# A change to a kernel

A Trainium2 kernel in raw Bass. Each change is traced through the code before it is run; then its result is given, and at the end why.

## The inputs

From the reference program:

~~~python
D_MODEL = 1024
BATCH = 1
SEQ = 512
DEPTH = 1
DEC_BATCH = 8
DEC_SEQ = 1
PAST_LEN = 1024
PAGE_SIZE = 128
MIX_WIDTH = D_MODEL
H_M = 4
MIX_M = MIX_WIDTH // 2
DH_M = MIX_M // H_M
H_A = 4
MIX_A = MIX_WIDTH - MIX_M
DH_A = MIX_A // H_A
H_IDX = 4
D_IDX = 64
TOPK_MAX = 256
N_MEM = 256
H_C = 4
DH_C = D_MODEL // H_C
D_FF = ((8 * D_MODEL // 3 + 127) // 128) * 128
CONV_W = 3
CHUNK = 128
Q_BLOCK = 128
ROPE_THETA = 10000.0
EPS = 1e-6
N_IN = 4 * MIX_M + 2 * H_M + 3 * MIX_A + H_IDX * D_IDX + D_IDX + H_IDX
kernel_name = 'hymba_mlstm_dsa_memxattn_convffn_step'
~~~

The reference program's inputs, by name, type and shape:

~~~text
x_prompt: float32 [1, 512, 1024]
x_sample: float32 [8, 1, 1024]
mem_prompt: float32 [1, 256, 1024]
cache_k: float32 [1, 80, 128, 4, 128]
cache_v: float32 [1, 80, 128, 4, 128]
cache_idx_k: float32 [1, 80, 128, 64]
cache_mem_k: float32 [1, 8, 256, 4, 256]
cache_mem_v: float32 [1, 8, 256, 4, 256]
state_mlstm_c: float32 [1, 8, 4, 128, 128]
state_mlstm_n: float32 [1, 8, 4, 128]
state_mlstm_m: float32 [1, 8, 4]
state_conv: float32 [1, 8, 2, 5632]
page_table: int32 [8, 8]
norm_mix: float32 [1, 1024]
w_in: float32 [1, 1024, 3916]
b_if: float32 [1, 8]
mlstm_norm: float32 [1, 512]
q_norm: float32 [1, 128]
k_norm: float32 [1, 128]
w_out: float32 [1, 1024, 1024]
norm_cross: float32 [1, 1024]
norm_mem: float32 [1, 1024]
w_cq: float32 [1, 1024, 1024]
w_ck: float32 [1, 1024, 1024]
w_cv: float32 [1, 1024, 1024]
w_co: float32 [1, 1024, 1024]
cq_norm: float32 [1, 256]
ck_norm: float32 [1, 256]
norm_ffn: float32 [1, 1024]
w_up: float32 [1, 1024, 5632]
conv_w: float32 [1, 3, 5632]
conv_b: float32 [1, 5632]
w_down: float32 [1, 2816, 1024]
~~~

## The kernel

This version passes the check below. Parts that the changes do not touch are left out, as marked.

~~~python
import numpy as np
from contextlib import ExitStack
import concourse.bass as bass
from concourse import mybir
F32 = mybir.dt.float32
F32R = mybir.dt.float32r
I32 = mybir.dt.int32
U32 = mybir.dt.uint32
ALU = mybir.AluOpType
ACT = mybir.ActivationFunctionType
AX = mybir.AxisListType.X
P = 128
D = 1024
KT = D // P
SEQ = 512
NTT = SEQ // P
B = 8
T = SEQ + B
HALF = T // 2
H = 4
DH = 128
MIX = H * DH
D_IDX = 64
N_MISC = H * D_IDX + D_IDX + H + 2 * H
# ... lines 25 to 27 left out
NPG = 8
PAST = NPG * PAGE
TOPK_P = 128
TOPK_S = 256
# ... lines 32 to 53 left out
def build(nc, A, O, last_stage=99):
    with ExitStack() as ctx:
# ... lines 56 to 71 left out
        ident = sb("ident", [P, P])
        ones = sb("ones", [P, P])
# ... lines 74 to 77 left out
        own = sb("own", [B, H, B])
# ... lines 79 to 92 left out
        ptw = sb("ptw", [B * NPG, 1], I32)
        pidx = sb("pidx", [B * NPG, 4], U32)
        ptr = sb("ptr", [B, NPG], I32)
        G_MIX, G_CROSS, G_MEM, G_FFN, G_CQ, G_ML, G_CB = 0, 8, 16, 24, 32, 34, 38
        R0 = cursor[0]
        def reg(name, shape, at, dt=F32):
            return nc.alloc_sbuf_tensor_at(name, shape, dt, offset=R0 + 4 * at)
# ... lines 100 to 113 left out
        srow = reg("srow", [2 * B, SEQ + 8], 32624)
        svals = reg("svals", [2 * B, 2, TOPK_S], 33144)
        sidx = reg("sidx", [2 * B, TOPK_S], 33656, U32)
        rowf = reg("rowf", [B, TOPK_S], 33912)
        maskf = reg("maskf", [B, TOPK_S], 34168)
# ... lines 119 to 125 stand in the diff
        mss = reg("mss", [P, 2], 34752)
        row_ss = tiny[:, 112:117]
        mem_in = reg("mem_in", [P, 2, D], 30048)
        mk_t = reg("mk_t", [P, 2, D], 16576)
        mv_t = reg("mv_t", [P, 2, D], 18656)
# ... lines 131 to 140 stand in the diff
        dv_junk = reg("dv_junk", [P, D], 13456)
        xs_n = reg("xs_n", [P, KT, B], 14496)
        z_i = reg("z_i", [P, 3, T], 4160)
        m_tok = reg("m_tok", [P, NTT, N_MISC], 5720)
        ms_tok = reg("ms_tok", [B, N_MISC], 7048)
        m_rot = reg("m_rot", [P, NTT, 3 * P], 8320)
        ms_rot = reg("ms_rot", [B, 3 * P], 9856)
        m_tmp = reg("m_tmp", [P, 2, 5 * D_IDX], 10240)
# ... lines 149 to 162 left out
        v_step, a_step = sem("v_step"), sem("a_step")
        bank_full = [sem(f"bank{b}_full") for b in range(4)]
        bank_read = [sem(f"bank{b}_read") for b in range(4)]
        BANKS = [TA, TB, XA, XB]
        filled, taken = [0] * 4, [0] * 4
        def pe_bank(pe, b):
            if filled[b]:
                pe.wait_ge(bank_read[b], filled[b])
            filled[b] += 1
            return BANKS[b]
        def rd_bank(eng, b):
            taken[b] += 1
            eng.wait_ge(bank_full[b], taken[b])
            return BANKS[b]
# ... lines 177 to 181 left out
        def S(ins, s=None):
            signal(nc.scalar, ins, a_step if s is None else s)
        def V(ins, s=None):
            signal(nc.vector, ins, v_step if s is None else s)
# ... lines 186 to 189 left out
        def pe_product(s, out, m, kt, hi, lo, first=True, last=True, k0=0, ks=None):
            for k in ks or range(kt):
                for j, (w, x) in enumerate(((whi, hi), (whi, lo), (wlo, hi))):
# ... lines 193 to 198 left out
        def pe_sumsq(pe, stage, k, squares, width):
            pe.wait_ge(sq_ready, KT * stage + k + 1)
            w = width // 2
            for half in range(2):
                bank = pe_bank(pe, half) if k == 0 else BANKS[half]
                ins = nc.tensor.matmul(bank[:, 0:w], ones[:], squares[:, k % 2, half * w:(half + 1) * w],
# ... lines 205 to 213 left out
        def vec_norm(dve, stage, src, r, g0, h, width, lo=None):
            hi, lo = (ahi, alo) if lo is None else lo
            dve.wait_ge(rstd_ready, stage + 1)
            for k in range(KT + 1):
# ... lines 218 to 220 left out
                    nc.vector.scalar_tensor_tensor(h[:, k % 2, 0:width], src[:, k, 0:width], gains[:, g0 + k:g0 + k + 1],
                                                   r[:, 0:width], ALU.mult, ALU.mult).then_inc(hs_ready, 1)
                if k:
# ... lines 224 to 232 stand in the diff
        for g, first in (("aq", 12), ("ak", 16)):
            for h in range(H):
                at(first + h, 0, f"turn:{g}{h}")
# ... lines 236 to 247 left out
        ROT = 5 * D_IDX
# ... lines 249 to 255 left out
            V(nc.vector.tensor_tensor(out[:, :, 0], t1[:, :, 0], t2[:, :, 0], ALU.subtract))
            return nc.vector.tensor_tensor(out[:, :, 1], t1[:, :, 1], t2[:, :, 1], ALU.add)
# ... lines 258 to 268 stand in the diff
        def pe_misc(pe):
            tile_ready(pe, "iq1")
            tile_ready(pe, "ikw")
            r = D_IDX + 3 * H
            for tt in range(NTT + 1):
                w = P if tt < NTT else B
                bank = pe_bank(pe, tt % 2)
                for f, rows in ((0, P), (1, P), (2, r)):
                    m = nc.tensor.transpose(bank[0:w, f * P:f * P + rows], z_i[0:rows, f, tt * P:tt * P + w],
                                            ident[0:rows, 0:rows])
                m.then_inc(bank_full[tt % 2], 1)
        def pe_idx_back(pe):
            pe.wait_ge(m_rot_ready, NTT + 1)
            for f in range(3):
                bank = pe_bank(pe, f % 2)
                for tt in range(NTT):
# ... lines 285 to 296 stand in the diff
            n = (qt + 1) * P
            for h in range(H):
                r = D_IDX * (h % 2)
                nc.tensor.matmul(pe_bank(pe, h % 2)[:, 0:n], iqT[r:r + D_IDX, h // 2, qt * P:(qt + 1) * P],
# ... lines 301 to 326 stand in the diff
        def pe_turn(pe, name):
            tile_ready(pe, name)
            n = TI[name]
            z = z_a[:, n - 3] if n < 15 else z_m[:, n - 15]
            if name[:2] != "mq":
                bank = pe_bank(pe, 0)
                for tt in range(NTT):
                    m = nc.tensor.transpose(bank[:, tt * P:(tt + 1) * P], z[:, tt * P:(tt + 1) * P], ident[:])
                m.then_inc(bank_full[0], 1)
            if name[:2] != "mv":
                i = 0 if name[:2] == "mk" else 1
                nc.tensor.transpose(pe_bank(pe, i)[0:B, 0:P], z[:, SEQ:T], ident[:]).then_inc(bank_full[i], 1)
        def pe_back(pe, g, h):
            j = H * g + h
            pe.wait_ge(rt_ready, j + 1)
            bank = pe_bank(pe, 0)
            for tt in range(NTT):
                m = nc.tensor.transpose(bank[:, tt * P:(tt + 1) * P], rt[:, j % 2, tt, :], ident[:])
            m.then_inc(bank_full[0], 1)
        def pe_back_s(pe, g):
            pe.wait_ge(rs_ready, g + 1)
            bank = pe_bank(pe, 1)
            src = sw if g == 0 else s_tok[:, 0, :]
            for h in range(H):
                m = nc.tensor.transpose(bank[:, h * B:(h + 1) * B], src[:, h * DH:(h + 1) * DH], ident[0:B, 0:B])
            m.then_inc(bank_full[1], 1)
        def act_misc(act):
            for tt in range(NTT + 1):
                bank = rd_bank(act, tt % 2)
                dst, w = (m_tok[:, tt, :], P) if tt < NTT else (ms_tok[:], B)
                S(nc.scalar.copy(dst, bank[0:w, 0:N_MISC]), bank_read[tt % 2])
            act.sem_inc(misc_tok, 1)
        def act_gates(act):
            act.wait_ge(gate_abs, 1)
            S(nc.scalar.activation(tiny[:, 0:20], tiny[:, 0:20], ACT.Exp))
            S(nc.scalar.activation(tiny[:, 0:20], tiny[:, 0:20], ACT.Ln, bias=ones[:, 0:1]), gate_ln)
        def act_idx_back(act):
            for f in range(3):
# ... lines 365 to 372 stand in the diff
        def act_idx_score(act, qt):
            n = (qt + 1) * P
            for h in range(H):
                j = 4 * (qt - 1) + h
                bank = rd_bank(act, h % 2)
                if j >= 2:
                    act.wait_ge(rl_used, j - 1)
# ... lines 380 to 399 stand in the diff
            act.wait_ge(sem_in, k)
            S(nc.scalar.activation(x, x, ACT.Ln, bias=epsc[0:x.shape[0]], scale=1.0 / n))
            S(nc.scalar.activation(x, x, ACT.Exp, scale=-0.5), sem_out)
        def act_turn(act, name):
            g, h = name[:2], int(name[2])
            if g in ("aq", "ak"):
                j = h + (H if g == "ak" else 0)
                if j:
                    act.wait_ge(rt_ready, j)
                if j == H:
                    act.wait_ge(rs_ready, 1)
            dst = {"aq": rw[:, 0], "ak": rw[:, 0], "av": av_tok[:, :, h * DH:(h + 1) * DH],
                   "mk": mk_tok[:, :, h * DH:(h + 1) * DH], "mv": mv_tok[:, :, h * DH:(h + 1) * DH]}.get(g)
            if dst is not None:
                bank = rd_bank(act, 0)
                if g in ("aq", "ak"):
                    S(nc.scalar.activation(rw[:, 1], bank[:].rearrange("p (t d) -> p t d", t=NTT), ACT.Square), head_sq)
# ... lines 417 to 422 left out
            if g in ("aq", "ak"):
                act.sem_inc(heads_turned, 1)
# ... lines 425 to 427 left out
        def act_norm_head(act, j):
            k = jn(j // H, j % H) + 1
            act_rms_small(act, tiny[:, 20:24], DH, head_ss, k, head_rstd)
        def act_back(act, g, h):
# ... lines 432 to 434 left out
            act.sem_inc(back_ready, 1)
# ... lines 436 to 443 left out
        def vec_misc(dve):
            v = nc.vector
            dve.wait_ge(misc_tok, 1)
            dve.wait_ge(consts_in, 16 * 18)
            for tt in range(NTT + 1):
                prompt = tt < NTT
                x, rot, w = (m_tok[:, tt], m_rot[:, tt], P) if prompt else (ms_tok[:], ms_rot[:], B)
                tab = rope_i[:, tt] if prompt else rope_is[:]
# ... lines 452 to 466 stand in the diff
            V(nc.vector.scalar_tensor_tensor(f, f, 0.0, tiny[:, 0:20].rearrange("p (t h) -> p t h", h=H), ALU.min,
                                             ALU.subtract))
        def vec_new_score(dve):
            v = nc.vector
            t = rw[0:B, 2].rearrange("b t d -> b (t d)")[:, 0:256]
            V(v.tensor_tensor(t.rearrange("b (h d) -> b h d", h=H), ms_rot[:, 0:256].rearrange("b (h d) -> b h d", h=H),
                              ms_rot[:, 256:320].unsqueeze(1).to_broadcast([B, H, D_IDX]), ALU.mult))
            V(v.tensor_reduce(tiny[0:B, 96:100], t.rearrange("b (h d) -> b h d", h=H), AX, ALU.add))
            V(v.scalar_tensor_tensor(tiny[0:B, 100:104], tiny[0:B, 96:100], 0.0, ms_tok[:, ROT:ROT + H], ALU.max, ALU.mult))
            V(v.tensor_reduce(tiny[0:B, 41:42], tiny[0:B, 100:104], AX, ALU.add))
# ... lines 477 to 480 left out
        def vec_idx_score(dve, qt):
# ... lines 482 to 484 left out
            for h in range(H):
                dve.wait_ge(rl_ready, 4 * (qt - 1) + h + 1)
                w = iw_tok[:, qt, h:h + 1]
                if h == 0:
                    V(v.tensor_scalar(acc, tk[:, 2 + h % 2, 0:n], w, None, ALU.mult), rl_used)
                else:
                    V(v.scalar_tensor_tensor(acc, tk[:, 2 + h % 2, 0:n], w, acc, ALU.mult, ALU.add), rl_used)
            V(v.tensor_tensor(acc[:, qt * P:n], acc[:, qt * P:n], negm[:], ALU.add))
        def vec_idx_sel(dve, qt):
            v = nc.vector
            n = (qt + 1) * P
            acc = tk[:, qt % 2, 0:n]
            take_rounds(acc, tiny[:, 24:32], TOPK_P // 8)
# ... lines 498 to 512 stand in the diff
            row = srow[:, 0:SEQ + 1]
            if rounds_done[0] == 0:
                dve.wait_ge(srow_ready, 1)
                V(v.memset(srow[0:B, SEQ:SEQ + 1], TAKEN))
            for r in range(rounds_done[0], rounds_done[0] + n):
                m8 = svals[:, 0, r * 8:(r + 1) * 8]
                V(v.max(m8, row))
                V(v.max_index(sidx[:, r * 8:(r + 1) * 8], m8, row))
                V(v.match_replace(row, m8, row, TAKEN))
            rounds_done[0] += n
        def pe_sidx_merge(pe):
            pe.wait_ge(halves_ready, 1)
            nc.tensor.matmul(pe_bank(pe, 2)[0:B, 0:2 * TOPK_S], ident[0:2 * B, B:2 * B],
                             svals[:].rearrange("b a k -> b (a k)"), start=True, stop=True).then_inc(bank_full[2], 1)
        def vec_sidx_halves(dve):
            vec_rounds(dve, TOPK_S // 8 - rounds_done[0])
            V(nc.vector.tensor_copy(svals[:, 1], sidx[:]), halves_ready)
        def vec_sidx_merge(dve):
            v = nc.vector
            b = srow[0:B, 0:2 * TOPK_S]
            V(v.tensor_copy(b, rd_bank(dve, 2)[0:B, 0:2 * TOPK_S]), bank_read[2])
            dve.wait_ge(sv_stored, 16)
            V(v.tensor_tensor(maskf[:], svals[0:B, 0], srow[0:B, 0:TOPK_S][:, ::-1], ALU.is_ge))
            V(v.tensor_scalar(b[:, TOPK_S:], b[:, TOPK_S:], float(SEQ), None, ALU.add))
            V(v.tensor_tensor(rowf[:], svals[0:B, 1], srow[0:B, TOPK_S:2 * TOPK_S][:, ::-1], ALU.subtract))
            V(v.tensor_tensor(rowf[:], rowf[:], maskf[:], ALU.mult))
            V(v.tensor_tensor(rowf[:], rowf[:], srow[0:B, TOPK_S:2 * TOPK_S][:, ::-1], ALU.add))
            V(v.tensor_reduce(tiny[0:B, 40:41], rowf[:], AX, ALU.max))
            V(v.tensor_scalar(tiny[0:B, 40:41], tiny[0:B, 40:41], float(PAST), NEG, ALU.is_lt, ALU.mult))
            V(v.tensor_scalar(maskf[:], rowf[:], float(PAST), NEG, ALU.is_ge, ALU.mult))
            V(v.tensor_scalar(rowf[:], rowf[:], float(PAST - 1), None, ALU.min))
        def vec_sidx_lookup(dve, p0, p1):
            v = nc.vector
            d, e = tiny[0:B, 48:56], tiny[0:B, 56:64]
            acc, passed = srow[0:B, 0:TOPK_S], srow[0:B, TOPK_S:2 * TOPK_S]
            if p0 == 1:
# ... lines 549 to 556 left out
            if p1 == NPG:
                V(v.tensor_copy(rowf[:], acc), rows_found)
        def vec_norm_rope(dve, x, t1, t2, out, gain, tab, rstd_col, ready_s, j, w):
            v = nc.vector
            dve.wait_ge(head_rstd, j + 1)
            V(v.tensor_tensor(x, x, rstd_col.unsqueeze(2).to_broadcast([w, 4, DH]), ALU.mult))
            V(v.tensor_tensor(x, x, gain[0:w].unsqueeze(1).to_broadcast([w, 4, DH]), ALU.mult))
            spl = lambda y: y.rearrange("p t (a d) -> p t a d", a=2)
            V(rope(spl(x), spl(t1), spl(t2), spl(out), tab[0], tab[1]), ready_s)
        def vec_head_sum(dve, g, h):
            dve.wait_ge(heads_turned, H * g + h + 1)
            V(nc.vector.tensor_reduce(tiny[:, 20:24], rw[:, 1], AX, ALU.add), head_ss)
        def vec_head(dve, g, h):
# ... lines 570 to 575 left out
            vec_norm_rope(dve, rw[:, 0], rw[:, 1], rw[:, 2], rt[:, j % 2], (qg, kg)[g], tab, tiny[:, 20:24], rt_ready,
                          jn(g, h), P)
        def vec_head_s(dve, g):
            x = (sw[:] if g == 0 else s_tok[:, 0, :]).rearrange("b (h d) -> b h d", h=H)
            V(nc.vector.tensor_tensor(rw[0:B, 1], x, x, ALU.mult))
            V(nc.vector.tensor_reduce(tiny[0:B, 20:24], rw[0:B, 1], AX, ALU.add), head_ss)
            tab = [rope_ms[:, a].unsqueeze(1).to_broadcast([B, 4, DH // 2]) for a in range(2)]
            vec_norm_rope(dve, x, rw[0:B, 1], rw[0:B, 2], x, (qg, kg)[g], tab, tiny[0:B, 20:24], rs_ready, jn(g, H), B)
        def jn(g, h):
            return (H + 1) * g + h
        def pe_hooks(pe, n, q):
            for step in HOOKS.get((n, q), ()):
                what, _, arg = step.partition(":")
                if what == "misc":
                    pe_misc(pe)
                elif what == "idx_back":
                    pe_idx_back(pe)
                elif what == "idx_score":
# ... lines 594 to 599 stand in the diff
                    pe_att(pe, int(arg))
                elif what == "ml_prep":
                    pe_ml_prep(pe)
                elif what == "turn":
                    pe_turn(pe, arg)
                elif what == "back":
                    pe_back(pe, ("aq", "ak").index(arg[:2]), int(arg[2]))
                elif what == "back_s":
                    pe_back_s(pe, ("aq", "ak").index(arg))
        def act_hooks(act, n, q):
            for step in HOOKS.get((n, q), ()):
                what, _, arg = step.partition(":")
                if what == "misc":
                    act_misc(act)
                    act_gates(act)
                elif what == "idx_back":
                    act_idx_back(act)
                elif what == "idx_score":
# ... lines 618 to 623 stand in the diff
                    act_att(act, int(arg))
                elif what == "ml_prep":
                    act_ml_prep(act)
                elif what == "turn":
                    act_turn(act, arg)
                elif what == "norm":
                    act_norm_head(act, H * ("aq", "ak").index(arg[:2]) + int(arg[2]))
                elif what == "back":
                    act_back(act, ("aq", "ak").index(arg[:2]), int(arg[2]))
                elif what == "head_s":
                    act_rms_small(act, tiny[0:B, 20:24], DH, head_ss, jn(("aq", "ak").index(arg), H) + 1, head_rstd)
                elif what == "back_s":
                    act_back_s(act, ("aq", "ak").index(arg))
        def vec_hooks(dve, n, q):
            for step in HOOKS.get((n, q), ()):
                what, _, arg = step.partition(":")
                if what == "misc":
                    vec_misc(dve)
                    vec_gates(dve)
# ... lines 643 to 650 stand in the diff
                    vec_att(dve, int(arg))
                elif what == "ml_prep":
                    vec_ml_prep(dve)
                elif what == "idx_sel":
                    vec_idx_sel(dve, int(arg))
                elif what == "turn" and arg[:2] in ("aq", "ak"):
                    vec_head_sum(dve, ("aq", "ak").index(arg[:2]), int(arg[2]))
                elif what == "norm":
                    vec_head(dve, ("aq", "ak").index(arg[:2]), int(arg[2]))
                elif what == "head_s":
                    vec_head_s(dve, ("aq", "ak").index(arg))
        def pool_hooks(pool, n):
            c = {2: 0, 8: 1, 10: 2, 12: 3}.get(n)
            if c is not None:
# ... lines 665 to 671 stand in the diff
         ya_ready, dn_ready, rden_ready, qkn_ready, ab_ready, arow_ready, mrow_ready, mb_ready, em_ready, md_ready, dd_ready, wd_ready, nd_done,
         wv_ready, h_ready, hsq_ready, hrs_ready, sig_exp, ym_ready, n_ready, qm_ready, cs_in, sc_in,
         y_hi, y_lo, sst_ready, sx_a, sx_b, shs_ready) = (sem(x) for x in (
# ... lines 675 to 701 left out
        def sp_weights(sp, t):
            s = t % 2
            w = A[("w_ck", "w_cv", "w_out")[t // 8]][0].rearrange("(k p) c -> p k c", p=P)
# ... lines 705 to 711 stand in the diff
                act.wait_ge(x_in_s, 16 * (NTT + 2))
            S(nc.scalar.activation(PJ[1], mem_in[:, t].rearrange("p (a b) -> p a b", a=2), ACT.Square, accum_out=mss[:, t:t + 1]))
            if t == 1:
# ... lines 715 to 720 left out
        def pe_mem_in(pe):
# ... lines 722 to 724 left out
            for k in range(KT):
                for mt in range(2):
                    m = nc.tensor.transpose(mem_area(k)[:, mt * P:(mt + 1) * P], mem_in[:, mt, k * P:(k + 1) * P], ident[:])
# ... lines 728 to 769 left out
        def pe_att(pe, i):
            if 0 <= i - 1 < N_ATT:
# ... lines 772 to 776 left out
                m.then_inc(bank_full[0], 1)
            if i < N_ATT:
# ... lines 779 to 781 left out
                nc.tensor.matmul(pe_bank(pe, 2 + i % 2)[:, 0:(qt + 1) * P], z_a[:, h, qt * P:(qt + 1) * P],
                                 z_a[:, H + h, 0:(qt + 1) * P], start=True, stop=True).then_inc(bank_full[2 + i % 2], 1)
# ... lines 784 to 792 left out
        def act_att(act, i):
            if 0 <= i - 1 < N_ATT:
# ... lines 795 to 800 left out
                act.sem_inc(p_turned, 1)
# ... lines 802 to 832 left out
        sp = reg("sp_row", [HB, 2 * P + 1], 24544)[:]
        def pe_satt_rows(pe):
            pe.wait_ge(rows_found, 1)
# ... lines 836 to 840 left out
            m.then_inc(bank_full[2], 1)
# ... lines 842 to 848 left out
        def pool_satt(pool):
            def gather(cache, b):
# ... lines 851 to 880 left out
        def vec_satt_k(dve, b):
# ... lines 882 to 885 left out
            dve.sem_inc(k_used, 2)
        def vec_satt_sum(dve, b):
# ... lines 888 to 891 left out
            dve.sem_inc(sx_a, 1)
        def pe_satt_soft(pe):
# ... lines 894 to 898 left out
            nc.tensor.matmul(bank[0:HB, 2 * P:2 * P + 1], own[:].rearrange("r h b -> r (h b)"), tiny[0:B, 40:41],
                             start=False, stop=True).then_inc(bank_full[2], 1)
        def pe_satt_turn(pe):
# ... lines 902 to 905 left out
            nc.tensor.matmul(bank[:, 2 * HB:3 * HB], aw[0:HB, 1, 0:P], ident[0:HB, 0:HB], start=True,
                             stop=True).then_inc(bank_full[3], 1)
# ... lines 908 to 910 left out
        def vec_satt_soft(dve):
# ... lines 912 to 920 left out
            dve.sem_inc(spT_ready, 1)
# ... lines 922 to 937 left out
        def act_satt_v(act):
            act.wait_ge(v_used, B)
            S(nc.scalar.copy(S64[:, 0:HB], BANKS[1][:, 0:HB]), bank_read[1])
            act.sem_inc(satt_act, 1)
# ... lines 942 to 961 left out
        def pe_ml_prep(pe):
# ... lines 963 to 967 left out
            m.then_inc(bank_full[2], 1)
            pe.wait_ge(ab_ready, 1)
            for i in range(2):
# ... lines 971 to 973 left out
                m.then_inc(bank_full[0], 1)
        def act_ml_prep(act):
            for i in range(2):
                S(nc.scalar.copy(rows[:, i], rd_bank(act, 0)[0:H, :]), bank_read[0])
            act.sem_inc(arow_ready, 1)
# ... lines 979 to 987 left out
        def pe_ml_rows(pe, h):
            pe.wait_ge(mrow_ready, 1)
            for i, r in enumerate((2, 1)):
                nc.tensor.matmul(pe_bank(pe, i)[:], rowsel[0:H, h, :], rows[:, r], start=True,
                                 stop=True).then_inc(bank_full[i], 1)
# ... lines 993 to 1001 left out
        def pe_ml_score(pe, h, st):
            n = SEQ - st * P
            nc.tensor.matmul(pe_bank(pe, 2 + st % 2)[:, 0:n], z_m[:, H + h, st * P:(st + 1) * P],
                             z_m[:, h, st * P:SEQ], start=True, stop=True).then_inc(bank_full[2 + st % 2], 1)
# ... lines 1006 to 1015 left out
        def pe_ml(pe, h):
# ... lines 1017 to 1032 left out
            m.then_inc(bank_full[0], 1)
# ... lines 1034 to 1037 left out
            m.then_inc(bank_full[1], 1)
# ... lines 1039 to 1042 left out
            nc.tensor.matmul(pe_bank(pe, 0)[:], ones[:], hsq[:], start=True, stop=True).then_inc(bank_full[0], 1)
        def act_ml_m(act):
            S(nc.scalar.copy(mb[:], rd_bank(act, 0)[:]), bank_read[0])
            act.sem_inc(mb_ready, 1)
        def act_ml_em(act):
            S(nc.scalar.activation(em[:], rd_bank(act, 1)[:], ACT.Exp, scale=-1.0), bank_read[1])
            act.sem_inc(em_ready, 1)
        def act_ml(act, h):
# ... lines 1051 to 1057 left out
            for st in range(NTT):
# ... lines 1059 to 1065 left out
                act.sem_inc(dd_ready, 1)
# ... lines 1067 to 1093 left out
        def vec_ml(dve, h):
# ... lines 1095 to 1097 left out
            for st in range(NTT):
# ... lines 1099 to 1102 left out
                dve.sem_inc(wd_ready, 1)
# ... lines 1104 to 1150 left out
        def pe_mls(pe):
            pe.wait_ge(qm_ready, 1)
            nc.tensor.matmul(pe_bank(pe, 2)[:, 0:4 * HB], ones[0:B, :], qm[:].rearrange("r q h b -> r (q h b)"),
                             start=True, stop=True).then_inc(bank_full[2], 1)
            for b in range(B):
                for i in range(2):
                    nc.tensor.matmul(pe_bank(pe, 2 + i)[:], rowsel[:, b, :], s_tok[:, 1 + i, :], start=True,
                                     stop=True).then_inc(bank_full[2 + i], 1)
# ... lines 1159 to 1163 left out
            nc.tensor.matmul(pe_bank(pe, 0)[:, 0:HB], ones[:], sx[:, 1], start=True, stop=True).then_inc(bank_full[0], 1)
# ... lines 1165 to 1245 left out
        def vec_key_norm(dve):
# ... lines 1247 to 1251 left out
            dve.sem_inc(mk_ready, 1)
# ... lines 1253 to 1285 left out
        def act_mixers(act):
# ... lines 1287 to 1311 left out
            act.sem_inc(mix_stored, 1)
# ... lines 1313 to 1320 left out
        def vec_mixers(dve):
# ... lines 1322 to 1339 left out
            dve.sem_inc(ya_ready, 1)
# ... lines 1341 to 1401 left out
        def sp_stream(sp, stage, start=0):
# ... lines 1403 to 1525 left out
        def pe_turn_in(pe, k0, k1):
            pe.wait_ge(x_in_s, 16 * (NTT + 1) + 16 * 6)
            if k0 == 0:
# ... lines 1529 to 1531 left out
                m.then_inc(bank_full[2], 1)
            for k in range(k0, k1):
# ... lines 1534 to 1536 left out
                m.then_inc(bank_full[3 - k % 2], 1)
# ... lines 1538 to 1544 left out
        def vec_mem_keys(dve, f0, f1):
            v = nc.vector
            for f in range(f0, f1):
                V(v.tensor_scalar(mkT[:, f], rd_bank(dve, 2 + f % 2)[:, 0:NMEM], gains[:, G_CQ + f % 2:G_CQ + f % 2 + 1], SCALE_C,
                                  ALU.mult, ALU.mult), bank_read[2 + f % 2])
                dve.sem_inc(kn_ready, 1)
        def pe_mem_keys(pe, f0, f1):
            pe.wait_ge(mk_ready, 1)
            for f in range(f0, f1):
# ... lines 1554 to 1556 left out
                m.then_inc(bank_full[2 + f % 2], 1)
# ... lines 1558 to 1639 left out
        def pe_sumsq_prompt(pe, f):
            pe.wait_ge(sq_ready, 2 * KT + f + 1)
            nc.tensor.matmul(XA, ones[:], sq2[:, f % 2, 0:SEQ], start=(f == 0), stop=(f == KT - 1)).then_inc(sq_used, 1)
# ... lines 1643 to 1734 left out
        def act_query_rstd(act, h):
# ... lines 1736 to 1740 left out
            act.sem_inc(rq_ready, 1)
# ... lines 1742 to 1852 left out
        def vec_sample_rows(dve, i):
# ... lines 1854 to 1858 left out
            dve.sem_inc(ta_read, 1)
        def vec_key_rows(dve, table, n):
            for use in table.get(n, []):
# ... lines 1862 to 1867 left out
                nc.vector.tensor_tensor(k, k, bank.unsqueeze(1).to_broadcast([P, 2, SEQ]), ALU.mult).then_inc(ta_read, 1)
# ... lines 1869 to 1980 left out
        def pool_key(pool, m):
# ... lines 1982 to 1985 left out
            nc.gpsimd.tensor_tensor(k[:], k[:], qb[:, m % 2].unsqueeze(1).to_broadcast([P, 2, D]), ALU.mult).then_inc(kq_ready, 1)
# ... lines 1987 to 2002 left out
        def vec_sample_soft(dve):
            v = nc.vector
            V(v.tensor_copy(xp[:], ta_got(dve, "soft")[0:HB, 0:NMEM]))
            dve.sem_inc(ta_read, 1)
            V(v.tensor_reduce(xc[0:HB, 8:9], xp[:], AX, ALU.max))
            V(v.tensor_scalar(xc[0:HB, 9:10], xc[0:HB, 8:9], -SCALE_C, None, ALU.mult))
            dve.sem_inc(so_dve, 1)
# ... lines 2010 to 2013 left out
            dve.sem_inc(so_dve, 1)
        def vec_sample_turn(dve):
# ... lines 2016 to 2019 left out
            dve.sem_inc(ta_read, 1)
            dve.sem_inc(so_dve, 1)
        def act_sample_soft(act):
            act.wait_ge(so_dve, SO_MAX)
            S(nc.scalar.activation(xp[:], xp[:], ACT.Exp, bias=xc[0:HB, 9:10], scale=SCALE_C, accum_out=xc[0:HB, 10:11]))
            act.sem_inc(so_act, 1)
# ... lines 2026 to 2036 left out
        def act_sample_v(act):
            act.wait_ge(xs_used, B)
            S(nc.scalar.copy(xO[:], TB))
            act.sem_inc(so_act, 1)
# ... lines 2041 to 2045 left out
        def vec_sample_out(dve):
# ... lines 2047 to 2054 left out
            dve.sem_inc(so_dve, 1)
# ... lines 2056 to 2073 left out
        def act_sample_co(act):
# ... lines 2075 to 2078 left out
            act.sem_inc(so_act, 1)
# ... lines 2080 to 2097 left out
        def pe_hist(pe):
            pe.wait_ge(hist_in, 16)
            pe.wait_ge(rstd_ready, 3)
            for i in range(2):
# ... lines 2102 to 2105 left out
                m.then_inc(bank_full[2 + i], 1)
        def taps(j):
            return cw[:, j].unsqueeze(2).to_broadcast([P, 2 * NFT, B])
        def vec_hist(dve):
# ... lines 2110 to 2120 left out
            dve.sem_inc(so_dve, 1)
# ... lines 2122 to 2158 left out
        def vec_up(dve):
# ... lines 2160 to 2171 left out
            def sample_conv(i0, i1):
# ... lines 2173 to 2177 left out
                dve.sem_inc(so_dve, 1)
# ... lines 2179 to 2198 left out
        def pe_last(pe):
            for i in range(2 * NFT // 4):
# ... lines 2201 to 2203 left out
                m.then_inc(bank_full[i % 2], 1)
# ... lines 2205 to 2241 left out
        def pe_out(pe):
            for o in range(2):
                pe.wait_ge(out_free[o], BASE["down"][o] + KT // 2)
            for k in range(KT):
# ... lines 2246 to 2248 left out
                m.then_inc(bank_full[k % 2], 1)
            for i in range(2):
# ... lines 2251 to 2253 left out
                m.then_inc(bank_full[2 + i], 1)
# ... lines 2255 to 2265 left out
        def vec_out(dve):
            for i in range(2):
                V(nc.vector.tensor_copy(ys_tok[:, i * SEQ:(i + 1) * SEQ], rd_bank(dve, 2 + i)[0:B, :]), bank_read[2 + i])
            dve.sem_inc(so_dve, 1)
# ... lines 2270 to 2334 left out
        def _(sp):
# ... lines 2336 to 2339 left out
            for n, (name, col) in enumerate(IN_TILES):
# ... lines 2341 to 2343 left out
                if name == "ikw":
                    w = C_IQ + H * D_IDX
                    sp.dma_start(raw[:, s, :, 0:D_IDX + H], w_in[:, :, w:w + D_IDX + H]).then_inc(consts_in, 16)
                    sp.dma_start(raw[:, s, :, D_IDX + H:D_IDX + 3 * H], w_in[:, :, C_G:C_G + 2 * H]).then_inc(consts_in, 16)
                    sp.wait_ge(consts_in, 16 * 20)
                    sp.sem_inc(raw_full[s], 16)
# ... lines 2350 to 2384 left out
        def _(act):
# ... lines 2386 to 2437 left out
            for n, (name, _) in enumerate(IN_TILES):
# ... lines 2439 to 2443 left out
                if n == 2:
                    dst, rows = z_i[0:D_IDX + 3 * H, 2], D_IDX + 3 * H
# ... lines 2446 to 2451 left out
        def _(dve):
# ... lines 2453 to 2456 left out
            dve.sem_inc(sq_ready, KT)
            dve.wait_ge(consts_in, 16 * 18)
            ptf = tiny[0:B * NPG, 104:109]
# ... lines 2460 to 2467 left out
            V(v.tensor_tensor(xs_n[:], rd_bank(dve, 3)[:, 0:KT * B].rearrange("p (k b) -> p k b", k=KT),
                              gains[:, G_MIX:G_MIX + KT].unsqueeze(2).to_broadcast([P, KT, B]), ALU.mult), bank_read[3])
            dve.sem_inc(hs_ready, KT - 2)
            dve.wait_ge(xT_ready, 4)
            V(v.tensor_tensor(alo[:, :, SEQ:T], xs_n[:], ahi[:, :, SEQ:T].bitcast(F32), ALU.subtract))
            for k in range(KT):
# ... lines 2474 to 2479 stand in the diff
            vec_tail(dve)
        @block.tensor
        def _(pe):
# ... lines 2483 to 2485 left out
            t.transpose(pe_bank(pe, 0)[:, 0:82], vecs[:], ident[0:82, 0:82])
            bank = TA
            for j in range(3):
                m = t.transpose(bank[:, 128 + j * 44:128 + (j + 1) * 44], cwrows[:, j, :], ident[0:44, 0:44])
            m.then_inc(bank_full[0], 1)
            pe.wait_ge(xT_ready, 3)
            bank = pe_bank(pe, 3)
            for k in range(KT):
                m = t.transpose(bank[:, k * B:(k + 1) * B], xs_in[:, k * P:(k + 1) * P], ident[0:B, 0:B])
            m.then_inc(bank_full[3], 1)
            pe.wait_ge(hs_ready, 2)
            for k in range(KT):
                if k >= NTT:
                    pe.wait_ge(nlo_ready, k - NTT + 1)
                for tt in range(NTT):
                    m = t.transpose(in_area(k)[:, tt * P:(tt + 1) * P], x_in[:, tt, k * P:(k + 1) * P], ident[:])
# ... lines 2502 to 2506 left out
            pe.sem_inc(sq_used, KT)
# ... lines 2508 to 2546 left out
~~~

## The check

Each version is built for the chip and then run in the instruction-level simulator with its race detector on. The run must end, and the outputs must be finite and agree with the reference within bounds. A version can fail by a data race, a semaphore race, a deadlock, NaN or inf, wrong values, a read of memory that it has not written, or a refusal by the build. The simulator fills memory that was never written with NaN and refuses most reads of bytes that still belong to an earlier tile. The race detector takes semaphore waits and drains, with what follows from them, as order. Queue order serves between TensorE's matmuls and transposes, except in the row-tile case below; on another engine it does not order a compute instruction's write after an earlier compute instruction's read, whatever the distance. It also counts as data races, when nothing orders them, two engines on one PSUM bank and 32-partition quadrant, reads included; two matmuls from different row tiles of one tiling mode into one bank and quadrant; and two Pool instructions in which different Q7 cores both read or both write the same 16 partitions, the cores being counted from each operand's start partition. A wait on an engine's compute instruction covers its earlier compute instructions. Most reads of SBUF or PSUM bytes last written under another tensor's name are refused, padding included.

## Change 1, to the kernel above

~~~diff
--- before.py
+++ after.py
@@ -119,7 +119,12 @@
         sv = reg("sv", [B, MIX], 33912)
         rowT = reg("rowT", [P, 2, B], 34424, U32)
         maskT = reg("maskT", [P, 2, B], 34440)
-        iqS = reg("iqS", [D_IDX, H, B], 34456)
+        iqS = reg("iqS", [P, B, 32], 7368)
+        selB = reg("selB", [B, 2, 2, 2 * B], 7624)
+        m4 = reg("m4", [B, H], 7688)
+        lw = reg("lw", [B, 2, 4, 32], 7696)
+        wsel = reg("wsel", [P, 2, 2, 2, 2 * B], 7952)
+        rl_s = reg("rl_s", [P, 2, 4, P], 4160)
         iwb = reg("iwb", [P, B, H], 34488)
         tiny = reg("tiny", [P, 200], 34520)
         ya_s = reg("ya_s", [P, H, B], 34720)
@@ -131,10 +136,8 @@
         kvT = reg("kvT", [P, 2, NMEM], 23904)
         hmhi = nc.alloc_sbuf_tensor_at("hmhi", [P, KT, NMEM], F32R, offset=ahi_at)
         hmlo = nc.alloc_sbuf_tensor_at("hmlo", [P, KT, NMEM], F32R, offset=ahi_at + 4 * KT * T)
-        s_scr = reg("s_scr", [P, 4, 2, B, H], 7400)
-        s_sum = reg("s_sum", [P, 4, 2, B], 7656)
         sg = reg("sg", [B * NPG, 2048], 30048)
-        ikc = reg("ikc", [D_IDX, B * NPG, 32], 23904)
+        ikc = reg("ikc", [P, 16, B * NPG], 23904)
         x_in = reg("x_in", [P, NTT, D], 4160)
         xs_in = reg("xs_in", [B, D], 8320)
         sq_junk = reg("sq_junk", [P, D], 12416)
@@ -224,9 +227,9 @@
                     dve.wait_ge(nhi_ready, KT * stage + k)
                     nc.vector.tensor_tensor(lo[:, k - 1, 0:width], h[:, (k - 1) % 2, 0:width],
                                             hi[:, k - 1, 0:width].bitcast(F32), ALU.subtract).then_inc(nlo_ready, 1)
-        HOOKS = {(3, 1): ["misc"], (5, 2): ["idx_back"], (5, 3): ["idx_score:1"], (6, 0): ["gather:0"], (6, 3): ["idx_score:2"],
-                 (7, 1): ["idx_sel:1"], (8, 2): ["idx_score:3"], (8, 3): ["idx_sel:2"], (9, 0): ["gather:1"], (9, 1): ["idx_sel:3"],
-                 (11, 0): ["gather:2"], (13, 0): ["gather:3"], (14, 0): ["sidx"], (26, 0): ["ml_prep"],
+        HOOKS = {(3, 1): ["misc"], (5, 2): ["idx_back"], (5, 3): ["idx_score:1"], (6, 0): ["gather:0"], (6, 1): ["gscore:0"], (6, 3): ["idx_score:2"],
+                 (7, 1): ["idx_sel:1"], (8, 2): ["idx_score:3"], (8, 3): ["idx_sel:2"], (9, 0): ["gather:1"], (9, 1): ["gscore:1", "idx_sel:3"],
+                 (11, 0): ["gather:2"], (11, 1): ["gscore:2"], (13, 0): ["gather:3"], (13, 1): ["gscore:3"], (14, 0): ["sidx"], (26, 0): ["ml_prep"],
                  (19, 1): ["turn:mq0"], (20, 2): ["turn:mq1"], (21, 1): ["turn:mq2"], (21, 2): ["turn:mq3"]}
         def at(n, q, step):
             HOOKS.setdefault((n, q), []).append(step)
@@ -258,11 +261,11 @@
         def tile_ready(eng, name):
             s, u = uses(TI[name])
             eng.wait_ge(out_free[s], u + 1)
-        (misc_tok, gate_abs, gate_ln, iqT_ready, m_rot_ready, iwm_ready, rl_used, rl_ready, sg_full, ikc_full, s_scr_ready,
-         s_sum_ready, srow_ready, halves_ready, rows_found, rt_ready, rs_ready, head_sq, head_ss, head_rstd,
+        (misc_tok, gate_abs, gate_ln, iqT_ready, m_rot_ready, iwm_ready, rl_used, rl_ready, sg_full, ikc_full, rls_ready,
+         selB_ready, srow_ready, halves_ready, rows_found, rt_ready, rs_ready, head_sq, head_ss, head_rstd,
          back_ready, sv_stored, stores, pidx_ready) = (sem(x) for x in (
-             "misc_tok gate_abs gate_ln iqT_ready m_rot_ready iwm_ready rl_used rl_ready sg_full ikc_full s_scr_ready "
-             "s_sum_ready srow_ready halves_ready rows_found rt_ready rs_ready head_sq head_ss head_rstd "
+             "misc_tok gate_abs gate_ln iqT_ready m_rot_ready iwm_ready rl_used rl_ready sg_full ikc_full rls_ready "
+             "selB_ready srow_ready halves_ready rows_found rt_ready rs_ready head_sq head_ss head_rstd "
              "back_ready sv_stored stores pidx_ready").split())
         rt_stored = [sem("rt_stored0"), sem("rt_stored1")]
         heads_turned = sem("heads_turned")
@@ -285,12 +288,15 @@
                     m = nc.tensor.transpose(bank[:, tt * P:(tt + 1) * P], m_rot[:, tt, f * P:(f + 1) * P], ident[:])
                 m.then_inc(bank_full[f % 2], 1)
             bank = pe_bank(pe, 1)
-            for h in range(H):
-                m = nc.tensor.transpose(bank[0:D_IDX, h * B:(h + 1) * B], ms_rot[:, h * D_IDX:(h + 1) * D_IDX],
-                                        ident[0:B, 0:B])
+            for t in range(H + 1):
+                m = nc.tensor.transpose(bank[:, t * B:(t + 1) * B], ms_rot[:, t * D_IDX:(t + 2) * D_IDX], ident[0:B, 0:B])
             m.then_inc(bank_full[1], 1)
+            pe.wait_ge(selB_ready, 1)
             pe.wait_ge(iwm_ready, 1)
-            m = nc.tensor.matmul(pe_bank(pe, 0)[:, 0:B * H], ones[0:B, :], tiny[0:B, 64:96], start=True, stop=True)
+            bank = pe_bank(pe, 0)
+            for r in range(2):
+                m = nc.tensor.matmul(bank[:, r * 64:(r + 1) * 64], lw[:, r].rearrange("b g x -> b (g x)"),
+                                     selB[:].rearrange("b g s c -> b (g s c)"), start=True, stop=True)
             m.then_inc(bank_full[0], 1)
         def pe_idx_score(pe, qt):
             pe.wait_ge(iqT_ready, 3)
@@ -301,26 +307,28 @@
                                  iqT[r:r + D_IDX, 2, 0:n], start=True, stop=True).then_inc(bank_full[h % 2], 1)
         def pe_gather(pe, c):
             pe.wait_ge(sg_full, 16 * (c + 1))
-            for g in range(4):
-                bank = pe_bank(pe, g % 2)
+            for g in range(2):
+                bank = pe_bank(pe, g)
                 for r in range(8):
-                    m = nc.tensor.transpose(bank[0:D_IDX, r * D_IDX:(r + 1) * D_IDX],
-                                            sg[:, (g * 8 + r) * D_IDX:(g * 8 + r + 1) * D_IDX], ident[0:B * NPG, 0:B * NPG])
-                m.then_inc(bank_full[g % 2], 1)
-            pe.wait_ge(ikc_full, 4 * (c + 1))
+                    m = nc.tensor.transpose(bank[:, r * B * NPG:(r + 1) * B * NPG], sg[:, (g * 8 + r) * P:(g * 8 + r + 1) * P],
+                                            ident[0:B * NPG, 0:B * NPG])
+                m.then_inc(bank_full[g], 1)
+        def pe_gather_score(pe, c):
+            pe.wait_ge(ikc_full, 2 * (c + 1))
+            bank = pe_bank(pe, 2)
+            for b in range(B):
+                r, g = 32 * (b % 4), b // 4
+                m = nc.tensor.matmul(bank[r:r + 32, g * P:(g + 1) * P], iqS[:, b, :], ikc[:, :, b * NPG:(b + 1) * NPG],
+                                     start=True, stop=True)
+            m.then_inc(bank_full[2], 1)
+        def pe_sidx(pe):
+            pe.wait_ge(rls_ready, 4)
             bank = pe_bank(pe, 0)
-            for b in range(B):
-                for pg in range(2):
-                    j = (pg * B + b) * H
-                    p0 = b * NPG + 4 * pg
-                    m = nc.tensor.matmul(bank[:, j:j + H], ikc[:, p0:p0 + 4, :].rearrange("d a r -> d (a r)"),
-                                         iqS[:, :, b], start=True, stop=True)
-            m.then_inc(bank_full[0], 1)
-        def pe_sidx(pe):
-            pe.wait_ge(s_sum_ready, 1)
-            bank = pe_bank(pe, 0)
-            for c in range(4):
-                m = nc.tensor.transpose(bank[0:2 * B, c * P:(c + 1) * P], s_sum[:, c].rearrange("p g b -> p (g b)"), ident[:])
+            for r in range(2):
+                for n, (g, s) in enumerate(((0, 0), (0, 1), (1, 0), (1, 1))):
+                    keys = rl_s[:, s].rearrange("p c (x q) -> p (c x) q", q=NPG)[:, :, 4 * g:4 * g + 4]
+                    m = nc.tensor.matmul(bank[0:2 * B, r * 256:(r + 1) * 256], wsel[:, r, g, s], keys,
+                                         start=(n == 0), stop=(n == 3))
             m.then_inc(bank_full[0], 1)
             nc.tensor.matmul(pe_bank(pe, 1)[0:2 * B, 0:1], own[:, 0:2, :].rearrange("r h b -> r (h b)"), tiny[0:B, 41:42],
                              start=True, stop=True).then_inc(bank_full[1], 1)
@@ -365,8 +373,12 @@
                 bank = rd_bank(act, f % 2)
                 S(nc.scalar.copy(iqT[:, f, :], bank[:]), bank_read[f % 2])
                 act.sem_inc(iqT_ready, 1)
-            S(nc.scalar.copy(iqS[:].rearrange("d h b -> d (h b)"), rd_bank(act, 1)[0:D_IDX, 0:H * B]), bank_read[1])
-            S(nc.scalar.copy(iwb[:].rearrange("p b h -> p (b h)"), rd_bank(act, 0)[:, 0:H * B]), bank_read[0])
+            act.wait_ge(selB_ready, 1)
+            q = rd_bank(act, 1)[:, 0:(H + 1) * B].rearrange("p (h b) -> p b h", b=B)
+            S(nc.scalar.copy(iqS[0:D_IDX, :, 0:H], q[0:D_IDX, :, 0:H]))
+            S(nc.scalar.copy(iqS[D_IDX:P, :, H + 1:2 * H], q[D_IDX:P, :, 0:H - 1]))
+            S(nc.scalar.copy(iqS[D_IDX:P, :, H:H + 1], q[D_IDX:P, :, H:H + 1]), bank_read[1])
+            S(nc.scalar.copy(wsel[:].rearrange("p r g s c -> p (r g s c)"), rd_bank(act, 0)[:, 0:P]), bank_read[0])
             act.dma_start(O["p_idx_k"][0, 0].rearrange("(t p) d -> p t d", p=P),
                           m_rot[:, :, H * D_IDX:ROT]).then_inc(stores, 16)
             act.dma_start(O["s_idx_k"][0, :, 0, :], ms_rot[:, H * D_IDX:ROT]).then_inc(stores, 16)
@@ -380,20 +392,20 @@
                 S(nc.scalar.activation(tk[:, 2 + h % 2, 0:n], bank[:, 0:n], ACT.Relu), bank_read[h % 2])
                 act.sem_inc(rl_ready, 1)
         def act_gather(act, c):
-            for g in range(4):
-                bank = rd_bank(act, g % 2)
-                S(nc.scalar.copy(ikc[:, :, g * 8:(g + 1) * 8].rearrange("d q r -> d r q"),
-                                 bank[0:D_IDX, :].rearrange("d (r q) -> d r q", r=8)), bank_read[g % 2])
+            for g in range(2):
+                bank = rd_bank(act, g)
+                S(nc.scalar.copy(ikc[:, g * 8:(g + 1) * 8, :], bank[:].rearrange("p (r q) -> p r q", r=8)), bank_read[g])
                 act.sem_inc(ikc_full, 1)
-            S(nc.scalar.activation(s_scr[:, c].rearrange("p g b h -> p (g b h)"), rd_bank(act, 0)[:, 0:2 * B * H],
-                                   ACT.Relu), bank_read[0])
-            act.sem_inc(s_scr_ready, 1)
+        def act_gather_score(act, c):
+            S(nc.scalar.activation(rl_s[:, :, c, :], rd_bank(act, 2)[:, 0:2 * P].rearrange("p (s k) -> p s k", s=2), ACT.Relu),
+              bank_read[2])
+            act.sem_inc(rls_ready, 1)
         def act_sidx(act):
             bank = rd_bank(act, 0)
-            for c in range(4):
-                S(nc.scalar.copy(srow[:, 0:SEQ].rearrange("b (g c r) -> b g c r", g=4, c=4)[:, :, c],
-                                 bank[0:2 * B, c * P:(c + 1) * P].rearrange("b (g r) -> b g r", g=4)),
-                  bank_read[0] if c == 3 else None)
+            for r in range(2):
+                S(nc.scalar.copy(srow[:, 0:SEQ].rearrange("b (q x r) -> b r x q", q=4, r=2)[:, r],
+                                 bank[0:2 * B, r * 256:(r + 1) * 256].rearrange("b (x q) -> b x q", q=4)),
+                  bank_read[0] if r else None)
             S(nc.scalar.copy(srow[:, SEQ:SEQ + 1], rd_bank(act, 1)[0:2 * B, 0:1]), bank_read[1])
             act.sem_inc(srow_ready, 1)
         def act_rms_small(act, x, n, sem_in, k, sem_out):
@@ -452,15 +464,26 @@
                 cos, sin = (tab[:, a].unsqueeze(1).to_broadcast([w, 5, D_IDX // 2]) for a in range(2))
                 V(rope(halves(x[:, 0:ROT], 5), halves(m_tmp[0:w, 0], 5), halves(m_tmp[0:w, 1], 5),
                        halves(rot[:, 0:ROT], 5), cos, sin))
-                V(v.tensor_copy(rot[:, ROT:ROT + D_IDX], rot[:, H * D_IDX:ROT]), m_rot_ready)
+                V(v.tensor_copy(rot[:, ROT:ROT + D_IDX], rot[:, H * D_IDX:ROT] if prompt else rot[:, 0:D_IDX]), m_rot_ready)
                 if prompt:
                     V(v.tensor_copy(iw_tok[:, tt], x[:, ROT:ROT + H]))
                 V(v.tensor_tensor(gt[0:w, tt], x[:, ROT + H:N_MISC], bif[0:w], ALU.add))
             f = gt[:, :, H:2 * H]
             ab = tiny[:, 0:20].rearrange("p (t h) -> p t h", h=H)
             V(v.scalar_tensor_tensor(ab, f, -1.0, f, ALU.mult, ALU.min), gate_abs)
-            V(v.tensor_tensor(tiny[0:B, 64:96].rearrange("r (b h) -> r b h", b=B), own[:].rearrange("r h b -> r b h"),
-                              ms_tok[:, ROT:ROT + H].unsqueeze(1).to_broadcast([B, B, H]), ALU.mult), iwm_ready)
+            for r in range(2):
+                V(v.tensor_tensor(lw[:, r, :, r * H:(r + 1) * H], m4[:].unsqueeze(2).to_broadcast([B, 4, H]),
+                                  ms_tok[:, ROT:ROT + H].unsqueeze(1).to_broadcast([B, 4, H]), ALU.mult),
+                  iwm_ready if r else None)
+        def vec_sample_sel(dve):
+            v = nc.vector
+            for t in (iqS, lw, selB):
+                V(v.memset(t[:], 0.0))
+            V(v.tensor_tensor(m4[:], own[:, 0, 0:4], own[:, 0, 4:8], ALU.add))
+            for g in range(2):
+                for s in range(2):
+                    V(v.tensor_copy(selB[:, g, s, g * B + 4 * s:g * B + 4 * s + 4], own[:, 0, 4 * s:4 * s + 4]),
+                      selB_ready if g and s else None)
         def vec_gates(dve):
             f = gt[:, :, H:2 * H]
             dve.wait_ge(gate_ln, 1)
@@ -498,15 +521,6 @@
             o = (0, 2, 5)[qt - 1]
             V(v.tensor_scalar(selb[:, o:o + qt + 1, :].rearrange("p a b -> p (a b)"), acc, 0.1 * TAKEN, NEG,
                               ALU.is_gt, ALU.mult))
-        def vec_gather(dve, c):
-            if c < 3:
-                return
-            v = nc.vector
-            dve.wait_ge(s_scr_ready, 4)
-            x = s_scr[:].rearrange("p c g b h -> p (c g) (b h)")
-            V(v.tensor_tensor(x, x, iwb[:].rearrange("p b h -> p (b h)").unsqueeze(1).to_broadcast([P, 8, B * H]), ALU.mult))
-            V(v.tensor_reduce(s_sum[:].rearrange("p c g b -> p (c g b)"),
-                              s_scr[:].rearrange("p c g b h -> p (c g b) h"), AX, ALU.add), s_sum_ready)
         rounds_done = [0]
         def vec_rounds(dve, n):
             v = nc.vector
@@ -594,6 +608,8 @@
                     pe_idx_score(pe, int(arg))
                 elif what == "gather":
                     pe_gather(pe, int(arg))
+                elif what == "gscore":
+                    pe_gather_score(pe, int(arg))
                 elif what == "sidx":
                     pe_sidx(pe)
                 elif what == "att":
@@ -618,6 +634,8 @@
                     act_idx_score(act, int(arg))
                 elif what == "gather":
                     act_gather(act, int(arg))
+                elif what == "gscore":
+                    act_gather_score(act, int(arg))
                 elif what == "sidx":
                     act_sidx(act)
                 elif what == "att":
@@ -643,8 +661,6 @@
                     vec_new_score(dve)
                 elif what == "idx_score":
                     vec_idx_score(dve, int(arg))
-                elif what == "gather":
-                    vec_gather(dve, int(arg))
                 elif what == "rounds":
                     vec_rounds(dve, int(arg))
                 elif what == "att":
@@ -665,7 +681,7 @@
                 if c == 0:
                     pool.wait_ge(pidx_ready, 1)
                 else:
-                    pool.wait_ge(ikc_full, 4 * c)
+                    pool.wait_ge(ikc_full, 2 * c)
                 nc.gpsimd.indirect_dma_start(sg[:], None, A["cache_idx_k"][0].rearrange("n (c r) d -> (n c) (r d)", c=4),
                                              bass.IndirectOffsetOnAxis(ap=pidx[:, c:c + 1], axis=0)).then_inc(sg_full, 16)
         (att_max, att_exp, att_p, p_turned, pv_done, k_row, k_used, rowT_ready, sp_max, satt_act, sp_ready, spT_ready, v_used,
@@ -705,7 +721,7 @@
             sp.wait_ge(split_full[s], mem_base(t))
             sp.dma_start(raw[:, s], w[:, :, t % 8 * P:(t % 8 + 1) * P]).then_inc(raw_full[s], 16)
         def sp_mem(sp):
-            sp.wait_ge(ikc_full, 16)
+            sp.wait_ge(ikc_full, 8)
             sp.dma_start(mem_in[:], A["mem_prompt"][0].rearrange("(t p) d -> p t d", p=P)).then_inc(x_in_s, 16)
         def act_mem_square(act, t):
             if t == 0:
@@ -2474,6 +2490,7 @@
                 dve.wait_ge(nhi_ready, k + 1)
                 v.scalar_tensor_tensor(alo[:, k, 0:SEQ], in_area(k), gains[:, G_MIX + k:G_MIX + k + 1],
                                        ahi[:, k, 0:SEQ].bitcast(F32), ALU.mult, ALU.subtract).then_inc(nlo_ready, 1)
+            vec_sample_sel(dve)
             for n in range(N_IN):
                 for q in range(4):
                     vec_hooks(dve, n, q)
~~~

### Trace

1. Hunks in order.
- Regions: `iqS` becomes [P, B, 32] at 7368. New are `selB` at 7624, `m4` at 7688, `lw` at 7696, `wsel` at 7952 and `rl_s` at 4160.
- `s_scr` and `s_sum` go. `ikc` becomes [P, 16, 64] at 23904.
- HOOKS gain `gscore:0..3` at (6,1), (9,1), (11,1), (13,1).
- Semaphores `s_scr_ready` and `s_sum_ready` become `rls_ready` and `selB_ready`.
- `pe_idx_back`: five 128-row transposes in bank 1, two selector matmuls in bank 0.
- `pe_gather`: two banks of 8 transposes. `pe_gather_score`: 8 matmuls into bank 2. `pe_sidx`: 8 accumulating matmuls in bank 0.
- `act_idx_back`: three copies into `iqS`, one into `wsel`. `act_gather`, `act_gather_score` and `act_sidx` follow the new layouts.
- `vec_misc`: the sample copy's source changes and `lw` is built. `vec_sample_sel` is added, `vec_gather` removed.
- Dispatch lines for `gscore`; the pool waits `2 * c`, `sp_mem` waits 8; a call of `vec_sample_sel` before the tile loop.

2. Key layout. Row p of `sg` holds 32 keys of 64 values. Block i of 128 columns holds key 2i and key 2i+1, so after the transpose key 2i is on partitions 0-63 and 2i+1 on 64-127. g=0 covers i=0..7, g=1 covers 8..15. Each bank takes 8*64 = 512 columns, exactly 2 KiB. `ikc[:, g * 8:(g + 1) * 8, :]` takes them in the same order.

3. Query layout. Transpose t takes `ms_rot` columns 64t to 64t+128, the last ending at 384 = 3*P. The lower half holds head t for t=0..3. The upper half holds head t+1 for t=0..2, and for t=4 columns 320:384, which the changed copy fills with head 0. `iqS` columns 0..3 take the lower half, 5..7 the upper heads 1..3, 4 the upper head 0. The logic agrees with step 2.

4. Scores. For b=0, r=0 and g=0; for b=5, r=32 and g=1; for b=7, r=96 and g=1. Each matmul has K=128, M=32 and N=16*8=128. Does the second `start=True` in a quadrant harm the first? By the Trainium skill's page on PSUM it clears written-bits and leaves data, and the first result is already complete. All eight use one full row tile and differ in column tile only, so the two-row-tile clash does not arise.

5. Weights. `lw[b, r, gg, 4r+h]` = (b%4==gg)*w[b,h]. `selB[b, g, s, 8g+4s+j]` = (b==4s+j). The product places w[4s+gg, h] on partition 32gg+4r+h at column 8g+b, as `pe_sidx` needs. There, keys are [P, 64, 4], 256 columns, four matmuls per r with start at n=0. The start for r=1 meets a finished r=0 half. `act_sidx` writes index q*128 + x*2 + r, with x = 16c+i; that is key 32c+2i+r of page q. Correct.

6. Counts. `ikc_full` rises 2 per c: PE waits 2(c+1), the pool 2c, SP 8. `rls_ready` reaches 4 after c=3 and `pe_sidx` waits 4. `selB_ready` and `iwm_ready` each rise once. The removed waits on `s_scr_ready` and `s_sum_ready` have no remaining users. Bank 2 is filled by PE and taken by ACT once per gscore. ACT overwrites `ikc` for c+1 only after PE transposes that follow the c score matmuls in queue order.

7. Addresses, added up in words from R0.
- `z_i`: 4160 + 3*520 = 5720. `rl_s` ends at 5184, inside it; its last printed reader is `pe_misc` at (3,1), long before (6,1).
- `m_tok`: 5720 + 4*332 = 7048, with N_MISC = 256+64+4+8 = 332.
- `ms_tok`: 7048 + 332 = 7380.
- `iqS`: 7368 to 7624. `selB` to 7688, `m4` to 7692, `lw` 7696 to 7952, `wsel` to 8080, below `m_rot` at 8320.
So `iqS` begins 12 words before `ms_tok` ends. The shared bytes are `ms_tok[:, 320:332]`, the index weights and gates, and `iqS[0:8, 0, 0:12]`. The old `s_scr` at 7400 lay clear of them.

8. Who writes these bytes in turn? `V(v.memset(t[:], 0.0))` zeroes `iqS` before the tile loop. At (3,1) `act_misc` executes `S(nc.scalar.copy(dst, bank[0:w, 0:N_MISC]) ...)` with dst `ms_tok[:]`, rewriting words 7368..7379 on partitions 0-7 under the name `ms_tok`. At (5,2) `iqS[0:D_IDX, :, 0:H]` rewrites only columns 0..3 there. The two other copies cover partitions 64-127. Columns 4..11 of sample 0, partitions 0-7, stay as `ms_tok` gate values, not zeros.

9. The first `pe_gather_score`, b=0, loads `iqS[:, b, :]`, all 32 columns on all 128 partitions. It therefore reads those 8 words per partition, last written under another tensor's name, which the check refuses. Were it let through, columns 4..7 would add gate values times even-key elements to the odd-key scores.

10. Second consequence. `vec_new_score` reads `ms_tok[:, ROT:ROT + H]`, the four words that ACT's first `iqS` copy overwrites. It runs under `misc` at (3,1) on the DVE and the copy at (5,2) on ACT; whether a wait orders the two is not traced here. If ACT writes first and it is ordered, that read is also a read of foreign bytes; if nothing orders the two, it is a race. The `lw` build reads the same words in `vec_misc` at (3,1), well before (5,2).

11. `x_in` spans 4160 to 8256, under the memsets of `vec_sample_sel`. The DVE waits `nhi_ready` for k=7 and reads `in_area(7)` first, so PE's transposes of `x_in` are past. This closes as far as the printed lines go.

12. Weighing: the layout algebra and the counts hold, but the `iqS` placement overlaps the tail of `ms_tok`. The foreign read by the first score matmul happens on every schedule. A race between the `iqS` copy and `vec_new_score` could be met slightly earlier, but depends on an order not traced here. Wrong values rank behind both. The forecast is a refused read of another tensor's bytes.

Verdict before the run: it reads memory that it has not written, or goes out of bounds (chance of passing: 4 in 100).

### Result

The version failed with a data race.

~~~text
RaceCondition: Single-core race (core 0)
WRITE(ms_tok_125) without proper synchronization with prior op WRITE(iqS_100) which is DVE instruction #23, but this WRITE is only synchronized with DVE instructions through #22.
Prior Instruction I-3155 : DVE Memset out=[dt.float32@iqS_100_set:[[256, 128], [1, 256]]] mode=Const constant=0  update:S[v_step]++1
Current Instruction I-947 : ACT TensorCopy wait:S[bank0_full]>=4 out=[dt.float32@ms_tok_125_set:[[332, 8], [1, 332]]] in=[dt.float32@PS_set+2048:[[4096, 8], [1, 332]]]  update:S[bank0_read]++1
~~~

## Trying a fix

Steps 7 and 8 found it: `iqS_100`, zeroed by DVE Memset #23, starts at word 7368, while ACT's copy I-947 writes `ms_tok_125` through 7379, synchronized only through #22. The new `iqS` placement is at fault; the five packed regions must start beyond `ms_tok`.

~~~diff
--- before.py
+++ after.py
@@ -120,9 +120,9 @@
         rowT = reg("rowT", [P, 2, B], 34424, U32)
         maskT = reg("maskT", [P, 2, B], 34440)
-        iqS = reg("iqS", [P, B, 32], 7368)
-        selB = reg("selB", [B, 2, 2, 2 * B], 7624)
-        m4 = reg("m4", [B, H], 7688)
-        lw = reg("lw", [B, 2, 4, 32], 7696)
-        wsel = reg("wsel", [P, 2, 2, 2, 2 * B], 7952)
+        iqS = reg("iqS", [P, B, 32], 7384)
+        selB = reg("selB", [B, 2, 2, 2 * B], 7640)
+        m4 = reg("m4", [B, H], 7704)
+        lw = reg("lw", [B, 2, 4, 32], 7712)
+        wsel = reg("wsel", [P, 2, 2, 2, 2 * B], 7968)
         rl_s = reg("rl_s", [P, 2, 4, P], 4160)
         iwb = reg("iwb", [P, B, H], 34488)
~~~

All five regions move by 16 words, so `iqS` covers 7384 to 7640 and `ms_tok` ends at 7380. `wsel` ends at 8096, below `m_rot` at 8320 and still inside the old `x_in` span. The separation also protects `vec_new_score`. No count changes. The remaining risk is a left-out region in the added 16 words, or a hidden ordering fault around bank 2 or `rl_s`; a pass is more likely than not. Chance of passing: 75 in 100.

The patched version passed the check.

The run confirms that the shift removes the reported clash, and no second fault showed; the patched version was not run on a chip. The patch cures the fault by separating the bytes and gives up none of the new layout; the packed block only ends 16 words later. "Steps 7 and 8 found it" says too much: step 7 found the overlap and step 8 named both writes, but neither found that no wait orders them. "the five packed regions must start beyond `ms_tok`" overstates it: `selB`, `m4`, `lw` and `wsel` already did, and moved only to make room for `iqS`.

## Why change 1 failed

The deciding rule is the checker's: two engines' writes to shared bytes need an order from semaphore waits or drains. The Trainium skill's overview agrees that unsynchronised access to the same memory is a hazard. Before the change the memset did not exist, and `s_scr` began at 7400, clear of `ms_tok`.

On a chip the missing order is real, though the memset probably finishes long before ACT gets there. Harm does not need that race: even in the intended order, `ms_tok` values stay in `iqS` columns 4 to 11 of sample 0, and those in columns 4 to 7 enter the odd-key scores (not run).

The trace in hindsight. Step 7 found the overlap exactly, but step 8 went wrong: "Who writes these bytes in turn?" was answered with the memset first and `act_misc` "rewriting" after it. That order was assumed from the place in the program. The memset is on DVE and the copy on ACT, and the printed `act_misc` waits on another engine only through `rd_bank`, on PE's `bank_full`. ACT's first wait in the printed hooks that covers the memset is `act.wait_ge(gate_abs, 1)` in `act_gates`, which runs after `act_misc` at (3,1); `act.wait_ge(selB_ready, 1)` in `act_idx_back` comes only at (5,2). Testing the write pair there would have given the race, which comes before the score matmul's read in step 9.

Step 12 then ranked a race only between the `iqS` copy and `vec_new_score`, and put it second. Its claim that the foreign read happens "on every schedule" rests on the same assumed order: a memset landing after the ACT write would leave zeros written under `iqS`'s own name. The foreign read of step 9 was never reached in this run; the patched version lacks it, as it lacks step 10's clash, because the regions no longer meet.

Step 11 asked only about `x_in` under the memsets, not about later writers of the same bytes.

To carry over. When a new buffer at a hand-set offset overlaps another that the kernel uses, earlier or later, test each pair of accesses from different engines, at least one of them a write, for a wait or drain that orders them, before following which value survives to a read. Add start and length in words for every neighbour.
